# A change to a kernel

A Trainium2 kernel in raw Bass. Each change is traced through the code before it is run; then its result is given, and at the end why.

## The inputs

From the reference program:

~~~python
D_MODEL = 1024
BATCH = 1
SEQ = 512
DEPTH = 1
CHUNK = 64
N_MEM = 256
EPS = 1e-6
A_HEADS = 16
A_KV_HEADS = 2
A_HEAD_DIM = 64
A_GROUP = A_HEADS // A_KV_HEADS
WINDOW = 128
WIN_CHUNKS = WINDOW // CHUNK
KEY_SPAN = WIN_CHUNKS * CHUNK
REL_BUCKETS = 32
REL_MAX_DIST = WINDOW
X_HEADS = 4
X_HEAD_DIM = 128
POOL_WINDOWS = (2, 4, 8, 16)
POOL_GROUPS = len(POOL_WINDOWS)
POOL_GROUP_DIM = 128
POOL_WIDTH = POOL_GROUPS * POOL_GROUP_DIM
N_BRANCH = 3
D_FF = -(-8 * D_MODEL // 768) * 256
A_Q = A_HEADS * A_HEAD_DIM
A_KV = A_KV_HEADS * A_HEAD_DIM
X_Q = X_HEADS * X_HEAD_DIM
IN_COLS = A_Q + 2 * A_KV + X_Q + POOL_WIDTH + N_BRANCH * D_MODEL
kernel_name = "hybrid_swa_sink_pool_memxattn_block"
_drawn_inputs = setup_inputs
def setup_inputs(seed: int = 0) -> dict:
    key = jax.random.key(seed)
    ks = jax.random.split(key, 24)
    f32 = jnp.float32
    def nrm(k, shape, fan_in):
        return jax.random.normal(k, shape, f32) * (fan_in ** -0.5)
    def gain(k, shape):
        return jnp.ones(shape, f32) + 0.02 * jax.random.normal(k, shape, f32)
    L = DEPTH
    return {
        "x": jax.random.normal(ks[0], (BATCH, SEQ, D_MODEL), f32),
        "mem": jax.random.normal(ks[1], (BATCH, N_MEM, D_MODEL), f32),
        "norm_mix_pre": gain(ks[2], (L, D_MODEL)),
        "norm_mix_post": gain(ks[3], (L, D_MODEL)),
        "norm_mem": gain(ks[4], (L, D_MODEL)),
        "w_in": nrm(ks[5], (L, D_MODEL, IN_COLS), D_MODEL),
        "rel_bias": 0.1 * jax.random.normal(ks[6], (REL_BUCKETS, A_HEADS), f32),
        "attn_sinks": 0.5 * jax.random.normal(ks[7], (L, A_HEADS), f32),
        "w_mem_kv": nrm(ks[8], (L, D_MODEL, 2 * X_Q), D_MODEL),
        "w_pool_map": nrm(ks[9], (L, POOL_GROUPS, POOL_GROUP_DIM, POOL_GROUP_DIM), POOL_GROUP_DIM),
        "pool_scale": gain(ks[10], (L, POOL_WIDTH)),
        "w_branch_a": nrm(ks[11], (L, A_Q, D_MODEL), A_Q),
        "w_branch_x": nrm(ks[12], (L, X_Q, D_MODEL), X_Q),
        "w_branch_p": nrm(ks[13], (L, POOL_WIDTH, D_MODEL), POOL_WIDTH),
        "w_out": nrm(ks[14], (L, D_MODEL, D_MODEL), D_MODEL),
        "norm_ffn_pre": gain(ks[15], (L, D_MODEL)),
        "norm_ffn_post": gain(ks[16], (L, D_MODEL)),
        "w_ffn_gate": nrm(ks[17], (L, D_MODEL, D_FF), D_MODEL),
        "w_ffn_up": nrm(ks[18], (L, D_MODEL, D_FF), D_MODEL),
        "w_ffn_down": nrm(ks[19], (L, D_FF, D_MODEL), D_FF),
    }
def setup_inputs(seed=0):
    import zlib
    import numpy as np
    out = dict(_drawn_inputs(seed))
    spreads = {}
    factors = {'norm_mix_pre': 3.073,
     'norm_mix_post': 3.653,
     'norm_mem': 8.0,
     'rel_bias': 14.997,
     'attn_sinks': 64.0,
     'pool_scale': 9.841,
     'norm_ffn_pre': 3.447,
     'norm_ffn_post': 51.976}
    for name, (base, spread) in spreads.items():
        noise = np.random.default_rng([zlib.crc32(name.encode()), seed]).standard_normal(out[name].shape)
        drawn = base * np.exp(spread * noise) if base else spread * noise
        out[name] = __import__('jax').numpy.asarray(drawn.astype(out[name].dtype))
    for name, factor in factors.items():
        out[name] = (out[name] * factor).astype(out[name].dtype)
    return out
~~~

## The kernel

This version passes the check below. Parts that the changes do not touch are left out, as marked.

~~~python
import math
from contextlib import ExitStack
import numpy as np
import concourse.bass as bass
from concourse import mybir
F32 = mybir.dt.float32
F32R = mybir.dt.float32r
BF16 = mybir.dt.bfloat16
ALU = mybir.AluOpType
ACT = mybir.ActivationFunctionType
AX_X = mybir.AxisListType.X
P = 128
SEQ, D, N_MEM = 512, 1024, 256
TT, MT, KT = SEQ // P, N_MEM // P, D // P
# ... lines 15 to 21 left out
D_FF = 2816
FT = D_FF // P
# ... lines 24 to 37 left out
BLOCK_K = 4
BATCH = 7
K0 = 4 * BLOCK_K
PAIRS = FT // 2 - 1
# ... lines 42 to 58 left out
def products():
    return [("P1", "A11", "B11", "A"), ("P2", "A12", "B21", "B"), ("P6", "S2", "T2", "A"), ("P5", "S1", "T1", "C"),
            ("P7", "S3", "T3", "A"), ("P4", "A22", "T4", "D"), ("P3", "S4", "B22", "C")]
def down_products():
    return [("A11", "W11", "C21", True), ("A12", "W21", "C11", True), ("S1", "W11", "C22", True), ("S2", "W11", "C21", False),
            ("S3", "W12", "C21", False), ("S4", "W22", "C12", False), ("A22", "W21", "C21", False)]
def plan():
# ... lines 66 to 87 left out
    stream += [("down", k) for k in range(K0, FT)]
    return steps, stream
def encoder_block(nc, x, x_t, mem_t, g_mix_pre, g_mix_post, g_mem, w_in, rel_bias, sinks, w_mem_kv, w_pool_map,
# ... lines 91 to 130 left out
    x_in = sb("x_in", 128, [P, TT, D])
# ... lines 132 to 134 left out
    x_diag = sb("x_diag", 170, [P, TT, P])
# ... lines 136 to 150 left out
    x1 = sb("x1", 128, [P, TT, D])
    g_post_b = sb("g_post_b", 144, [P, D])
    h2 = {}
    for i, b in enumerate(("B11", "B21", "B12", "B22")):
        h2[b] = [sb(f"{b}_{part}", 148 + 8 * i + 4 * m, [P, 4, 2 * P], F32R) for m, part in enumerate(("hi", "lo"))]
    for i, b in enumerate(("T1", "T2", "T3", "T4")):
        h2[b] = [sb(f"{b}_{part}", 40 + 8 * i + 4 * m, [P, 4, 2 * P], F32R) for m, part in enumerate(("hi", "lo"))]
    y = [sb(f"y{i}", 180 + 4 * i, [P, D]) for i in range(2)]
    g_ffn_pre_b = sb("g_ffn_pre_b", 188, [P, D])
    f = sb("f", 84, [P, FT, SEQ])
# ... lines 161 to 164 left out
    op_slot = [[sb(f"op{i}_{part}", a, [P, 4, 2 * P], F32R) for a, part in zip(at, ("hi", "lo"))]
# ... lines 166 to 168 left out
    y_post = [sb(f"y_post{i}", 32 + 4 * i, [P, D]) for i in range(2)]
    w_block = {b: sb(b, a, [P, BLOCK_K, 512]) for b, a in (("W11", 148), ("W21", 156), ("W22", 172), ("W12", 180))}
    s_sum = {b: sb(b, a, [P, BLOCK_K, 2 * P]) for b, a in (("S1", 188), ("S2", 164), ("S4", 168))}
# ... lines 172 to 177 left out
    down_at, WD_SLOT = [196, 180, 172], (0, 1, 2, 0, 1, 2)
    wd_hi = [sb(f"wd_hi{k}", a, [P, D], F32R) for k, a in enumerate(down_at)]
    wd_lo = [sb(f"wd_lo{k}", a + 4, [P, D], F32R) for k, a in enumerate(down_at)]
    down_f_at, DF_SLOT = [20, 164, 168, 188], (0, 1, 2, 0, 3, 1)
    df_hi = [sb(f"df_hi{k}", a, [P, SEQ], F32R) for k, a in enumerate(down_f_at)]
    df_lo = [sb(f"df_lo{k}", a + 2, [P, SEQ], F32R) for k, a in enumerate(down_f_at)]
    w_map = sb("w_map", 204, [P, 4, P])
    square1 = sb("square1", 204, [P, D], BF16)
    ident = sb("ident", 206, [P, P])
    ones = sb("ones", 196, [P, P])
    small_at = [206.5]
    def small(name, shape):
        t = sb(name, small_at[0], shape)
        small_at[0] += 32 * math.ceil(4 * int(np.prod(shape[1:])) / 32) / KB
        return t
    sink = small("sink", [P, GROUPS, 4])
    scale_p = small("scale_p", [P, 4])
    inv_count = small("inv_count", [P, PAD])
# ... lines 196 to 202 stand in the diff
    neg_max = small("neg_max", [P, 8])
    sink_gap = small("sink_gap", [P, 8])
    row_sum = small("row_sum", [P, 8])
    denom = small("denom", [P, 8])
    inv_denom = small("inv_denom", [P, 8])
# ... lines 208 to 214 stand in the diff
        def bk(i):
            return pair[i // 2][:, i % 2, :]
        def row_bank(t, h):
            return bk(2 * PAIR_OF[t] + h)
        scores, turned = pair[2], pair[3]
        O_BANK, OUTER_BANK = 3, {"k": 4, "v": 5, "mem_sum": 7}
        bank_of, bank_before = [], {}
        for n, t in enumerate(tiles):
            if t[0] == "mem":
# ... lines 224 to 241 left out
        x_loaded = [sem(f"x_loaded{i}") for i in range(TT)]
        xT_loaded = [sem(f"xT_loaded{i}") for i in range(4)]
        x_diag_ready, x_scaled, x_row_ready = (sem(n) for n in ("x_diag_ready", "x_scaled", "x_row_ready"))
        x_again = [sem(f"x_again{i}") for i in range(TT)]
# ... lines 246 to 255 left out
        squares_summed, rstd_ready = sem("squares_summed"), sem("rstd_ready")
# ... lines 257 to 264 left out
        out_full, rows_gained, x1_ready = sem("out_full"), sem("rows_gained"), sem("x1_ready")
# ... lines 266 to 268 left out
        block_in = {b: sem(f"{b}_in") for b in ("A11", "A12", "A21", "A22")}
# ... lines 270 to 275 left out
        sums_made, c2_full = sem("sums_made"), sem("c2_full")
        down_used, down_full, result_ready, stored = (sem(n) for n in ("down_used", "down_full", "result_ready", "stored"))
# ... lines 278 to 310 left out
        def split_at(s):
# ... lines 312 to 318 left out
            return wd_hi[WD_SLOT[n - K0]][:, :], wd_lo[WD_SLOT[n - K0]][:, :]
        def wait_split_free(eng, s):
# ... lines 321 to 330 left out
            elif kind == "ffn" and n == 3:
                eng.wait_ge(out_full, TT)
            elif kind == "down":
                i = n - K0
                if i == 0:
                    eng.wait_ge(blocks_out, 4 * PAIRS)
                elif i == 3:
                    eng.wait_ge(down_used, 1)
                else:
                    eng.wait_ge(blocks_split, block_number({1: 4, 2: 5, 4: BATCH + 4, 5: BATCH + 5}[i], 2))
# ... lines 341 to 351 left out
        def block_sources(q):
            g, m = divmod(q, BATCH)
            a, w = down_products()[m][:2]
            return [f_block(a, g), w_block[w][:, 0:2, :], w_block[w][:, 2:4, :]]
        def block_bank(name, r):
            return row_bank(2 * (int(name[1]) - 1) + r, int(name[2]) - 1)
# ... lines 358 to 366 left out
        def split_lo(eng, s):
            eng.wait_ge(weights_hi, s + 1)
            hi, lo = split_at(s)
            eng.tensor_tensor(lo, raw_view(s), hi.bitcast(F32), ALU.subtract).then_inc(weights_split, 1)
# ... lines 371 to 418 left out
        def _(sp):
# ... lines 420 to 464 left out
            for t in range(TT):
# ... lines 466 to 483 left out
            for t in range(TT):
                sp.dma_start(x1[:, t, :], x[P * t:P * t + P, :]).then_inc(x_again[t], 16)
            sp.dma_start(g_post_b[:, :], row_bcast(g_mix_post)).then_inc(gain_loaded["post"], 16)
# ... lines 487 to 496 left out
            load_block("A12", 1)
# ... lines 498 to 500 left out
            with sp.Fori(2, PAIRS + 1) as j:
# ... lines 502 to 505 left out
                load_block("A12", j)
# ... lines 507 to 509 left out
            sp.dma_start(g_post_b[:, :], row_bcast(g_ffn_post)).then_inc(gain_loaded["ffn_post"], 16)
# ... lines 511 to 518 left out
            first_down = at_stream[("down", K0)] // 2
# ... lines 520 to 531 left out
            sp.wait_ge(down_used, 2)
            load_w_block("W12", 1)
            sp.wait_ge(down_used, 3)
            load_w_block("W22", 1)
            for t in range(TT):
# ... lines 537 to 540 left out
            sp.wait_ge(stored, 32 * TT)
        @block.gpsimd
        def _(pool):
# ... lines 544 to 551 left out
                               pattern=[[-1, P]], channel_multiplier=1).then_inc(consts_ready, 1)
            pool.memset(k_dup[:, :, 0:CHUNK], 0.0).then_inc(pads_ready, 1)
            pool.memset(vT[:, 0:CHUNK], 0.0).then_inc(pads_ready, 1)
            pool.wait_ge(consts_ready, PAD + 2)
            chain = [1]
            def link(ins):
                chain[0] += 1
                ins.then_inc(pool_chain, 1)
                pool.wait_ge(pool_chain, chain[0])
            def inverse_rms(n):
# ... lines 562 to 570 stand in the diff
                inverse_rms(n)
            pool.wait_ge(tile_merged, merged_no[("mem_sum", 0)])
            for m in range(MT):
                c = NORM_MEM + m
                pool.tensor_tensor(rstd[:, c:c + 1], meansq[:, c:c + 1], minus_half[:, :], ALU.pow).then_inc(mem_rstd_ready, 1)
            pool.wait_ge(rows_turned, E_V - KT)
            for i in range(4):
                pool.memset(pooled[i][:, 0:PAD], 0.0).then_inc(pads_ready, 1)
            pool.wait_ge(pads_ready, 6)
            for g, w in enumerate(POOL_WINDOWS):
# ... lines 581 to 587 left out
                while d < w:
                    nxt = pooled[2 + n % 2]
                    link(pool.tensor_tensor(nxt[:, PAD:], cur[:, PAD:], cur[:, PAD - d:PAD + SEQ - d], ALU.add))
                    cur, d, n = nxt, 2 * d, n + 1
                diff = pooled[2 + n % 2]
                link(pool.tensor_scalar(diff[:, PAD:], cur[:, PAD:], 1.0 / w, 0.0, ALU.mult, ALU.add))
                link(pool.tensor_tensor(diff[:, PAD:PAD + w - 1], cur[:, PAD:PAD + w - 1], inv_count[:, 0:w - 1], ALU.mult))
                pool.tensor_tensor(diff[:, PAD:], diff[:, PAD:], src[:, PAD:], ALU.subtract).then_inc(pool_diff_ready, 1)
            for n in range(NORM_MIX, NORM_POST):
                inverse_rms(n)
            pool.wait_ge(out_full, TT)
            pool.wait_ge(rows_turned, E_V - KT + 2 * TT)
            pool.wait_ge(turned_split, E_V + 4)
            for h in range(2):
                pool.tensor_tensor(plain[f"B{h + 1}1"][:, :, P:2 * P], h2_at(1, h, True).bitcast(F32),
                                   h2_at(1, h, False).bitcast(F32), ALU.add).then_inc(plain_ready, 1)
            pool.wait_ge(f_ready, 2 * BLOCK_K)
            for n, (out_, a, op, b) in enumerate((("S1", "A21", ALU.add, "A22"), ("S3", "A11", ALU.subtract, "A21"),
                                                  ("S2", "S1", ALU.subtract, "A11"), ("S4", "A12", ALU.subtract, "S2"))):
# ... lines 607 to 610 left out
            for n in range(NORM_POST, NORM_POST + TT):
# ... lines 612 to 615 left out
        def _(act):
# ... lines 617 to 624 left out
            def mean_square(src, n, scratch, h=0):
                c = norm_part[n] + h
                act.activation(scratch, src, ACT.Square, scale=1.0 / math.sqrt(D),
                               accum_out=part_meansq[:, c:c + 1]).then_inc(squares_summed, 1)
                act.wait_ge(squares_summed, c + 1)
# ... lines 630 to 689 left out
            for s in range(NS):
# ... lines 691 to 715 left out
                if s == X_SQUARES:
                    for t in range(TT):
                        act.wait_ge(x_loaded[t], 16)
                        mean_square(x_in[:, t, :], NORM_X + t, square0[:, :])
# ... lines 720 to 729 left out
            def h2_hi(t):
                for h in range(2):
                    act.wait_ge(rows_turned, E_V - KT + 2 * t + h + 1)
                    act.activation(h2_at(t, h, True), as4(row_bank(t, h)), ACT.Copy)\
                        .then_inc(turned_hi, 1)
            def plain_copy(t, signal=plain_ready):
                act.wait_ge(out_full, TT)
                for h in range(2):
                    act.wait_ge(turned_split, E_V + 2 * t + h + 1)
                    act.activation(plain[f"B{h + 1}{t // 2 + 1}"][:, :, P * (t % 2):P * (t % 2) + P], as4(row_bank(t, h)),
# ... lines 740 to 744 left out
            for t in range(TT):
# ... lines 746 to 748 left out
                for h in range(2):
                    mean_square(row_bank(t, h), NORM_MIX + 2 * t, square1[:, 0:512], h)
                if t == TT - 1:
                    plain_copy(2, plain_saved)
                act.wait_ge(x1_ready, t + 1)
                mean_square(x1[:, t, :], NORM_MIX + 2 * t + 1, square1[:, :])
# ... lines 755 to 772 left out
            def down_f_hi(k):
                i = k - K0
                if i == 0:
                    act.wait_ge(product_done, OPS * PAIRS)
                elif i == 3:
                    act.wait_ge(down_used, 1)
                else:
                    act.wait_ge(blocks_split, block_number({1: 3, 2: 5, 4: BATCH + 2, 5: BATCH + 3}[i], 0))
                if i >= 4:
                    act.wait_ge(sums_made, 2 * i - 6)
                act.wait_ge(f_ready, k + 1)
                act.activation(df_hi[DF_SLOT[i]][:, :], f[:, k, :], ACT.Copy).then_inc(f_hi_done, 1)
            def block_hi(q, piece):
                g, m = divmod(q, BATCH)
# ... lines 787 to 793 left out
                if piece == 0 and a[0] == "S":
                    if g == 0:
                        act.wait_ge(s_made, {"S1": 1, "S2": 3, "S3": 2, "S4": 4}[a])
                    else:
                        act.wait_ge(sums_made, int(a[1]))
                elif piece == 0 and g == 1:
                    act.wait_ge(f_ready, K0)
# ... lines 801 to 817 left out
            h2_hi(TT - 1)
            plain_copy(TT - 1)
# ... lines 820 to 864 left out
            down_tile_hi(K0)
# ... lines 866 to 880 left out
            down_tile_hi(K0 + 1)
            down_tile_hi(K0 + 2)
            whole_operand(BATCH)
            whole_operand(BATCH + 1)
            down_tile_hi(K0 + 3)
            act.wait_ge(c2_full, 1)
            act.wait_ge(f_ready, FT)
# ... lines 888 to 890 left out
            whole_operand(BATCH + 2)
            act.wait_ge(rows_added, 4)
            for r in range(2):
                copy_row(u_odd, "C21", BATCH, r)
            for m in (3, 4):
                whole_operand(BATCH + m)
            act.wait_ge(rows_added, 6)
            for r in range(2):
                copy_row(p_five, "C22", BATCH + 2, r)
            act.wait_ge(v_made, 1)
            for r in range(2):
                copy_row(u_two, "C21", BATCH + 3, r)
            whole_operand(BATCH + 5)
            act.wait_ge(rows_added, 8)
            copy_row(u_odd, "C21", BATCH + 4, 0)
            block_hi(BATCH + 6, 0)
            block_hi(BATCH + 6, 1)
            copy_row(u_odd, "C21", BATCH + 4, 1)
            block_hi(BATCH + 6, 2)
# ... lines 910 to 918 stand in the diff
            def link(ins):
                chain[0] += 1
                ins.then_inc(vec_chain, 1)
                dve.wait_ge(vec_chain, chain[0])
            def norm_rows(dst, src, n, gain):
                dve.wait_ge(rstd_ready, n + 1)
                dve.scalar_tensor_tensor(out=dst, in0=src, scalar=rstd[:, n:n + 1], in1=gain, op0=ALU.mult,
                                         op1=ALU.mult).then_inc(rows_normed, 1)
            def x_lo(e):
                dve.wait_ge(turned_hi, e + 1)
                dve.scalar_tensor_tensor(out=turned_at(e, False), in0=xT_in[:, e, :], scalar=g_pre_c[:, e:e + 1],
                                         in1=turned_at(e, True).bitcast(F32), op0=ALU.mult, op1=ALU.subtract)\
                   .then_inc(turned_split, 1)
            def scaled_take(t):
# ... lines 933 to 936 left out
                if kind == "k":
                    dve.wait_ge(pads_ready, 2)
                    for g in range(GROUPS):
                        for half in range(2):
                            ins = dve.tensor_tensor(k_dup[64 * half:64 * half + 64, g, CHUNK:],
                                                    src[64 * g:64 * g + 64, :], row[64 * g:64 * g + 64, :], ALU.mult)
# ... lines 943 to 962 left out
                dve.tensor_tensor(dst, src, row, ALU.mult).then_inc(tile_copied, 1)
# ... lines 964 to 967 left out
            def maxima(u):
                kind, a, b = unit_of(u)
                if u == 0:
# ... lines 971 to 973 left out
                    link(dve.tensor_copy(bias[:, :, :, :].rearrange("p g a k -> p (g a) k"), back))
# ... lines 975 to 980 left out
                if kind == "a":
                    for c in range(2):
                        if b == 0 and c == 0:
                            for i in range(2):
                                ins = dve.scalar_tensor_tensor(
                                    out=probs[:, 2 * i:2 * i + 2, CHUNK:],
                                    in0=scores[:, i, 0:2 * KEYS].rearrange("p (b k) -> p b k", b=2)[:, :, CHUNK:],
                                    scalar=A_SCALE, in1=bias[:, a, 2 * i:2 * i + 2, CHUNK:], op0=ALU.mult, op1=ALU.add)
                            ins.then_inc(scores_read, 1)
                            continue
                        dve.scalar_tensor_tensor(out=probs[:, 4 * c:4 * c + 4, :].rearrange("p (a b) k -> p a (b k)", a=2),
                                                 in0=scores[:, :, 2 * KEYS * c:2 * KEYS * c + 2 * KEYS], scalar=A_SCALE,
                                                 in1=bias[:, a, :, :].rearrange("p (a b) k -> p a (b k)", a=2),
                                                 op0=ALU.mult, op1=ALU.add).then_inc(scores_read, 1)
# ... lines 995 to 998 left out
                    link(dve.tensor_reduce(row_max[:, :], probs[:, :, :], AX_X, ALU.max))
                    link(dve.tensor_tensor(heads(row_max), heads(row_max), sinks_of, ALU.max))
                    dve.tensor_tensor(heads(sink_gap), sinks_of, heads(row_max), ALU.subtract)
                    dve.tensor_scalar(neg_max[:, :], row_max[:, :], -1.0, None, ALU.mult).then_inc(neg_max_ready, 1)
                else:
                    link(dve.tensor_reduce(row_max[:, 0:4].rearrange("p (a b) -> p a b", a=2),
                                           scores[:, :, :].rearrange("p a (b k) -> p a b k", b=2), AX_X, ALU.max))
                    dve.tensor_scalar(neg_max[:, 0:4], row_max[:, 0:4], -HD_SCALE, None, ALU.mult)\
                       .then_inc(neg_max_ready, 1)
            def normalise(u):
                kind, a, b = unit_of(u)
                dve.wait_ge(exps_done, u + 1)
                if kind == "a":
                    link(dve.tensor_tensor(denom[:, :], row_sum[:, :], sink_gap[:, :], ALU.add))
                    link(dve.reciprocal(inv_denom[:, :], denom[:, :]))
                    v, n, w = probs[:, :, :], 8, KEYS
                else:
                    link(dve.reciprocal(inv_denom[:, 0:4], row_sum[:, 0:4]))
                    v, n, w = probs[:, :, :].rearrange("p (t m) k -> p t (m k)", t=4), 4, N_MEM
                dve.tensor_tensor(v, v, inv_denom[:, 0:n].unsqueeze(2).to_broadcast([P, n, w]), ALU.mult)\
                   .then_inc(probs_ready, 1)
            def o_lo(u):
                dve.wait_ge(o_hi_done, u + 1)
                dve.tensor_tensor(o_at(u, False), o_psum(u), o_at(u, True).bitcast(F32), ALU.subtract)\
                   .then_inc(o_split, 1)
            def map_lo(g):
                dve.wait_ge(map_hi_done, g + 1)
                dve.scalar_tensor_tensor(out=op_lo[:, g, :], in0=bk(bank_of[tile_no[("map", g)]]), scalar=scale_p[:, g:g + 1],
                                         in1=op_hi[:, g, :].bitcast(F32), op0=ALU.mult, op1=ALU.subtract)\
                   .then_inc(tile_merged, 1)
            def merge(t):
# ... lines 1030 to 1038 left out
                dve.tensor_tensor(dst[:, :], bk(bank_of[n]), gate, ALU.mult).then_inc(tile_merged, 1)
                dve.wait_ge(tile_merged, merged_no[t])
                if kind != "a":
                    ins = dve.tensor_tensor(mixed[j % 2][:, :], mixed[j % 2][:, :], part[:, :], ALU.add)
                    if kind == "p":
                        link(ins)
                    else:
                        ins.then_inc(mixed_ready, 1)
            def merged_lo(j):
                dve.wait_ge(mrg_hi_done, j + 1)
                dve.tensor_tensor(mrg_lo[:, j, :], mixed[j % 2][:, :], mrg_hi[:, j, :].bitcast(F32), ALU.subtract)\
                   .then_inc(mrg_split, 1)
                dve.wait_ge(mrg_split, j + 1)
            def mem_evicted(t):
# ... lines 1053 to 1057 left out
                dve.tensor_scalar(meansq[:, c:c + MT], src[:, 0:MT], 1.0, EPS, ALU.mult, ALU.add).then_inc(tile_merged, 1)
                dve.wait_ge(mem_rows_out, 2 * MT)
                for m in range(MT):
                    dve.wait_ge(mem_rstd_ready, m + 1)
                    for rows in (as4(mk_rows[:, m, :]), mv[:, m, :, :]):
                        dve.tensor_scalar(rows, rows, rstd[:, c + m:c + m + 1], None, ALU.mult).then_inc(mem_scaled, 1)
            def mem_sum_of_squares():
                for h in range(2):
                    dve.wait_ge(mem_squared, h + 1)
                for n in (4, 2, 1):
                    ins = dve.tensor_tensor(mem_sq[:, 0:n, :], mem_sq[:, 0:n, :], mem_sq[:, n:2 * n, :], ALU.add)
                    if n > 1:
                        link(ins)
                    else:
                        ins.then_inc(mem_summed, 1)
            def mem_lo_of(k):
                dve.wait_ge(mem_hi_done, k + 1)
                dve.scalar_tensor_tensor(out=memT_lo[:, k, :], in0=memT_in[:, k, :], scalar=g_mem_c[:, k:k + 1],
                                         in1=memT_hi[:, k, :].bitcast(F32), op0=ALU.mult, op1=ALU.subtract)\
# ... lines 1077 to 1081 left out
            for k in range(2):
                mem_lo_of(k)
                hi, lo = split_at(k)
                for h, (hi_done, number, signal) in enumerate(((half_hi[k], 1, half_split[k]), (weights_hi, k + 1, weights_split))):
                    dve.wait_ge(hi_done, number)
                    cols = slice(4 * h, 4 * h + 4)
                    dve.tensor_tensor(lo[:, cols, :], raw_view(k)[:, cols, :], hi[:, cols, :].bitcast(F32), ALU.subtract)\
# ... lines 1089 to 1091 left out
            for s in range(NS):
# ... lines 1093 to 1110 left out
                if s == X_SQUARES:
                    for t in range(TT):
                        dve.wait_ge(rstd_ready, NORM_X + t + 1)
                        dve.tensor_scalar(x_diag[:, t, :], ident[:, :], rstd[:, NORM_X + t:NORM_X + t + 1], None, ALU.mult)\
# ... lines 1115 to 1124 left out
                    scaled_take(("v", 0))
                if s >= 1:
                    for t in steps[s - 1]:
                        if t in copied_no and t[0] not in ("k", "v"):
                            scaled_take(t)
                        if t[0] == "map":
                            map_lo(t[1])
                        elif t[0] in "axp":
                            merge(t)
                        elif t in merged_no:
                            mem_evicted(t)
                if s == MEM_SUM - 1:
                    mem_sum_of_squares()
                if s == 1:
                    dve.wait_ge(rel_loaded, 16)
                    ranges = bucket_ranges()
                    for n, (a, b, bucket) in enumerate(ranges):
                        ins = dve.tensor_copy(rel_row[:, a:b], relT[:, bucket:bucket + 1].to_broadcast([A_HEADS, b - a]))
                        if n == len(ranges) - 1:
                            ins = dve.memset(rel_row[:, b:192], 0.0)
                    ins.then_inc(rel_built, 1)
                if s == MEM_TURNS + 1:
                    for e in range(E_X, E_V):
                        dve.wait_ge(rows_turned, e + 1 - KT)
                        if e < E_MV:
                            m = e - E_X
                            ins = dve.tensor_copy(mk[:, :, P * m:P * m + P], as4(bk(4 + e % 4)))
                        else:
                            ins = dve.tensor_copy(v_c[:, 4 * (e - E_MV):4 * (e - E_MV) + 4, :], as4(bk(4 + e % 4)))
                        ins.then_inc(turned_split, 1)
            for t in steps[NS - 1]:
                merge(t)
            for j in (KT - 2, KT - 1):
                merged_lo(j)
            def gained(t, h, n, number, y=y):
                dve.wait_ge(squares_summed, norm_part[n] + h + 1)
# ... lines 1161 to 1166 stand in the diff
            def h2_lo(t):
                for h in range(2):
                    dve.wait_ge(turned_hi, E_X + 2 * t + h + 1)
                    dve.tensor_tensor(h2_at(t, h, False), as4(row_bank(t, h)), h2_at(t, h, True).bitcast(F32),
                                      ALU.subtract).then_inc(turned_split, 1)
            while done < at_stream[("ffn", 0)]:
                split_lo(dve, done)
                done += 1
            dve.wait_ge(gain_loaded["post"], 16)
            dve.wait_ge(gain_loaded["ffn_pre"], 16)
            for t in range(TT):
# ... lines 1178 to 1182 left out
                for h in range(2):
                    gained(t, h, NORM_MIX + 2 * t, 2 * t + h + 1)
                dve.wait_ge(rstd_ready, NORM_MIX + 2 * t + 1)
                add_rows(t, NORM_MIX + 2 * t, 0, D).then_inc(x1_ready, 1)
# ... lines 1187 to 1189 left out
                norm_rows(y[t % 2][:, :], x1[:, t, :], NORM_MIX + 2 * t + 1, g_ffn_pre_b[:, :])
            def operand_lo(j, m):
                hi, lo = op_slot[m % 4]
                dve.wait_ge(ops_hi, op_number(j, m))
                dve.tensor_tensor(lo[:, :, :], op_source(m), hi[:, :, :].bitcast(F32), ALU.subtract).then_inc(ops_split, 1)
            def weight_sum(j, n, first=False):
                out_, a, op, b = (("S1", "A21", ALU.add, "A22"), ("S2", "S1", ALU.subtract, "A11"),
                                  ("S3", "A11", ALU.subtract, "A21"), ("S4", "A12", ALU.subtract, "S2"))[n - 1]
# ... lines 1198 to 1207 left out
            def t_sum(t, a, b, number):
                dve.wait_ge(plain_ready, number)
                dve.tensor_tensor(plain[t][:, :, :], plain[a][:, :, :], plain[b][:, :, :], ALU.subtract)\
                   .then_inc(plain_ready, 1)
            def t_lo(b, number):
                hi, lo = h2[b]
                dve.wait_ge(t_hi_done, number)
                dve.tensor_tensor(lo[:, :, :], plain[b][:, :, :], hi[:, :, :].bitcast(F32), ALU.subtract).then_inc(t_split, 1)
            def first_f(i):
                dve.wait_ge(silu_ready, i + 1)
                dve.tensor_tensor(f[:, i, :], gate_out[:, i, :], bk(i), ALU.mult).then_inc(f_ready, 1)
            def block_out(dst, half, bank, u):
                dve.tensor_tensor(dst[:, :, 2 * P * half:2 * P * half + 2 * P], both(bank), kept[u][:, :, :], ALU.add)\
                   .then_inc(blocks_out, 1)
            def f_out(j):
                dve.wait_ge(silu_done, j)
                dve.tensor_tensor(f_pair(j), up_out[:, :, :], gate_out[:, :, :], ALU.mult).then_inc(f_ready, 2)
            def down_f_lo(k):
                i = k - K0
                dve.wait_ge(f_hi_done, i + 1)
                dve.tensor_tensor(df_lo[DF_SLOT[i]][:, :], f[:, k, :], df_hi[DF_SLOT[i]][:, :].bitcast(F32), ALU.subtract)\
                   .then_inc(f_split, 1)
            def block_lo(q, piece):
                dve.wait_ge(blocks_hi, block_number(q, piece))
                dve.tensor_tensor(block_parts(q, False)[piece], block_sources(q)[piece],
                                  block_parts(q, True)[piece].bitcast(F32), ALU.subtract).then_inc(blocks_split, 1)
            def w_diff(dst, a, b):
                dve.tensor_tensor(w_block[dst][:, :, :], w_block[a][:, :, :], w_block[b][:, :, :], ALU.subtract)\
                   .then_inc(t_made, 1)
            def add_row(bank, r, src):
                dve.tensor_tensor(block_bank(bank, r), block_bank(bank, r), src[:, r, :], ALU.add).then_inc(rows_added, 1)
            split_lo(dve, done)
            done += 1
            h2_lo(TT - 1)
# ... lines 1242 to 1296 left out
            def operand_split(q):
                for piece in range(3):
                    block_lo(q, piece)
# ... lines 1300 to 1302 left out
            def f_sum(out_, a, op, b):
                dve.tensor_tensor(f_block(out_, 1), f_block(a, 1), f_block(b, 1), op).then_inc(sums_made, 1)
            operand_split(1)
            down_tile_lo(K0)
            dve.wait_ge(block_loaded["W12"], 16)
            w_diff("W11", "W12", "W11")
            operand_split(2)
# ... lines 1310 to 1312 left out
            operand_split(3)
# ... lines 1314 to 1319 left out
            operand_split(4)
            operand_split(5)
            dve.wait_ge(blocks_split, block_number(3, 2))
            w_diff("W21", "W21", "W11")
            operand_split(6)
# ... lines 1325 to 1327 left out
            dve.tensor_tensor(p_five[:, :, :], p_five[:, :, :], u_two[:, :, :], ALU.add).then_inc(v_made, 1)
# ... lines 1329 to 1332 left out
            down_tile_lo(K0 + 1)
            dve.wait_ge(blocks_out, 4 * PAIRS)
            f_out(PAIRS)
            down_tile_lo(K0 + 2)
            operand_split(BATCH)
            dve.wait_ge(f_ready, K0)
            dve.wait_ge(s_made, 3)
            dve.wait_ge(blocks_split, block_number(2, 0))
            f_sum("S1", "A21", ALU.add, "A22")
            operand_split(BATCH + 1)
            down_tile_lo(K0 + 3)
            dve.wait_ge(down_used, 2)
            dve.wait_ge(sums_made, 1)
            f_sum("S2", "S1", ALU.subtract, "A11")
            f_sum("S3", "A11", ALU.subtract, "A21")
            dve.wait_ge(block_loaded["W12"], 32)
            dve.wait_ge(blocks_split, block_number(BATCH, 2))
            w_diff("W11", "W12", "W11")
            operand_split(BATCH + 2)
            dve.wait_ge(block_loaded["W22"], 32)
            dve.wait_ge(blocks_split, block_number(BATCH + 2, 2))
            w_diff("W11", "W22", "W11")
            operand_split(BATCH + 3)
            dve.wait_ge(t_made, 6)
# ... lines 1357 to 1370 stand in the diff
            down_tile_lo(K0 + 5)
            dve.wait_ge(u_copied, 18)
            dve.tensor_tensor(p_five[:, :, :], p_five[:, :, :], u_two[:, :, :], ALU.add).then_inc(v_made, 1)
            dve.wait_ge(v_made, 2)
            dve.wait_ge(rows_done, 2 * (BATCH + 5) + 2)
            for r in range(2):
                add_row("C12", r, p_five)
            dve.wait_ge(u_copied, 20)
            for r in range(2):
                add_row("C22", r, u_odd)
            for r in range(2):
                dve.wait_ge(rows_added, 11 + r)
                add_row("C22", r, c22_kept)
            dve.wait_ge(rows_done, 2 * (BATCH + 6) + 2)
            for r in range(2):
                add_row("C21", r, c21_kept)
            dve.wait_ge(rows_added, 16)
            dve.wait_ge(gain_loaded["ffn_post"], 16)
# ... lines 1389 to 1396 stand in the diff
        @block.tensor
        def _(pe):
            def three(dst, whi, wlo, xhi, xlo, first, last, swap=False, onto=False):
                pairs = [(whi, xhi), (whi, xlo), (wlo, xhi)]
                if swap:
                    pairs = [(xhi, whi), (xhi, wlo), (xlo, whi)]
                for n, (a, b) in enumerate(pairs):
                    ins = pe.matmul(dst, a, b, start=first and n == 0, stop=last and n == 2,
                                    skip_group_check=onto)
                return ins
# ... lines 1407 to 1410 left out
            def tile(t, s, midway=None):
# ... lines 1412 to 1447 left out
                for k in ks:
# ... lines 1449 to 1451 left out
                    ins = three(dst, whi[:, k, :], wlo[:, k, :], xhi[:, kx, :], xlo[:, kx, :],
# ... lines 1453 to 1456 left out
            def mem_row(k):
                def part(m, h):
                    cols = slice(4 * h, 4 * h + 4)
                    whi, wlo = (w[k % 3][:, cols, :].rearrange("p a c -> p (a c)") for w in (w_hi, w_lo))
                    return three(mem_bank(m, h), whi, wlo, memT_hi[:, k, P * m:P * m + P], memT_lo[:, k, P * m:P * m + P],
                                 k == 0, k == KT - 1, swap=True)
# ... lines 1463 to 1476 left out
            def unit_scores(u):
# ... lines 1478 to 1484 left out
                if kind == "a":
                    pe.wait_ge(tile_copied, copied_no[("q", 4 * a + 3)])
                    for n in range(8):
                        c, j, half = n // 4, n // 2 % 2, n % 2
                        pr, lo = 2 * half + j, 64 * half
                        at, ch = KEYS * (2 * c + pr % 2), 2 * b + c
                        ins = pe.matmul(scores[:, pr // 2, at:at + KEYS],
                                        q[lo:lo + 64, 2 * a + pr % 2, ch, :, :].rearrange("p j t -> p (j t)"),
                                        k_dup[lo:lo + 64, a, CHUNK * ch:CHUNK * ch + KEYS], start=True, stop=True)
# ... lines 1494 to 1535 left out
            for s in range(KT, NS):
# ... lines 1537 to 1544 left out
                if s == X_SCALE:
                    for t in range(TT):
# ... lines 1547 to 1565 left out
            def turn_h2(t):
                pe.wait_ge(rows_normed, t + 1)
                for h in range(2):
                    turn_to(row_bank(t, h), y[t % 2][:, 512 * h:512 * h + 512])
            for t in range(TT):
                if t == 1:
                    pe.wait_ge(tile_merged, merged_no[tiles[-1]])
                for k in range(KT):
# ... lines 1574 to 1576 left out
                    for h in range(2):
                        ins = three(row_bank(t, h), wo_hi[k][:, 512 * h:512 * h + 512], wo_lo[k][:, 512 * h:512 * h + 512],
                                    mrg_hi[:, k, P * t:P * t + P], mrg_lo[:, k, P * t:P * t + P],
                                    k == 0, k == KT - 1, swap=True)
# ... lines 1581 to 1583 left out
            def ffn_part(e, half):
                for k in range(KT):
                    xhi, xlo = h2[f"B{k // 4 + 1}{half + 1}"]
                    ins = three(bk(e)[:, 2 * P * half:2 * P * half + 2 * P], w_hi[e][:, k, :], w_lo[e][:, k, :],
                                xhi[:, k % 4, :], xlo[:, k % 4, :], k == 0, k == KT - 1)
                return ins
            for i in range(4):
                if i == 3:
                    turn_h2(TT - 1)
# ... lines 1593 to 1600 left out
            def product(j, m, first):
# ... lines 1602 to 1623 left out
                for i in range(2):
                    for k in range(4):
                        ins = three(both(bank)[:, i, :], whi[:, k, P * i:P * i + P],
                                    wlo[:, k, P * i:P * i + P], xhi[:, k, :], xlo[:, k, :],
                                    fresh and k == 0, k == 3, onto=not fresh)
# ... lines 1629 to 1634 left out
            def block_product(q):
                g, m = divmod(q, BATCH)
# ... lines 1637 to 1639 left out
                for r in range(2):
# ... lines 1641 to 1644 left out
                    if q == BATCH and r == 0:
                        pe.wait_ge(u_copied, 10)
                    if q == BATCH + 2 and r == 0:
                        pe.wait_ge(u_copied, 12)
                    if m == 3 and r == 0:
                        pe.wait_ge(u_copied, 12 * g + 2)
                    if m == 4:
                        pe.wait_ge(u_copied, 12 * g + 5 + r)
                    if m == 6:
                        pe.wait_ge(u_copied, 12 * g + 7 + r)
                    for k in range(BLOCK_K):
                        if r == 0 and k % 2 == 0:
                            pe.wait_ge(blocks_split, block_number(q, 1 + k // 2))
                        ins = three(block_bank(bank, r), bw_hi[q % 2][:, k, :], bw_lo[q % 2][:, k, :],
# ... lines 1659 to 1664 stand in the diff
                for h in halves:
                    first = i == 0 and t < 2 and h == 1
                    ins = three(row_bank(t, h), wd_hi[w][:, 512 * h:512 * h + 512], wd_lo[w][:, 512 * h:512 * h + 512],
                                df_hi[x][:, P * t:P * t + P], df_lo[x][:, P * t:P * t + P],
                                first, i in (0, 2, 3) or k == FT - 1, swap=True, onto=not first)
                return ins
            def down_ready(k):
                pe.wait_ge(weights_split, at_stream[("down", k)] + 1)
                pe.wait_ge(f_split, k - K0 + 1)
            def first_rows(k):
# ... lines 1675 to 1680 left out
            first_rows(K0)
            for m in range(2, BATCH):
                block_product(m)
            pe.wait_ge(rows_added, 4)
            for t in (2, 3):
                ins = down(t, K0)
            ins.then_inc(down_used, 1)
            down_ready(K0 + 1)
            pe.wait_ge(rows_added, 6)
            for t in range(TT):
                ins = down(t, K0 + 1)
            ins.then_inc(down_used, 1)
            down_ready(K0 + 2)
            for t in (2, 3):
                ins = down(t, K0 + 2)
            ins.then_inc(c2_full, 1)
            for t in range(2):
                ins = down(t, K0 + 2)
            ins.then_inc(down_used, 1)
            block_product(BATCH)
            block_product(BATCH + 1)
            first_rows(K0 + 3)
# ... lines 1703 to 1709 stand in the diff
                            if k == K0 + 4:
                                pe.wait_ge(rows_added, 8)
                        if t == 0 and h == 1 and k == K0 + 4:
                            pe.wait_ge(rows_added, 10)
                        if t == 2 and h == 0 and k == K0 + 3:
# ... lines 1715 to 1720 stand in the diff
def kernel(**inputs):
    import concourse.bacc as bacc
    from concourse.bass_utils import run_bass_kernel_spmd
    nc = bacc.Bacc("TRN2", target_bir_lowering=False, num_devices=1)
    arrays, args = {}, []
    for name in _INS:
        a = np.ascontiguousarray(inputs[name])
        if name != "rel_bias":
            a = a[0]
# ... lines 1730 to 1749 left out
~~~

## The check

Each version is built for the chip and then run in the instruction-level simulator with its race detector on. The run must end, and the outputs must be finite and agree with the reference within bounds. A version can fail by a data race, a semaphore race, a deadlock, NaN or inf, wrong values, a read of memory that it has not written, or a refusal by the build. The simulator fills memory that was never written with NaN and refuses most reads of bytes that still belong to an earlier tile.

## Change 1, to the kernel above

~~~diff
--- before.py
+++ after.py
@@ -196,7 +196,7 @@
     minus_half, warm = small("minus_half", [P, 1]), small("warm", [P, 1])
     inv_d, g_mem_c = small("inv_d", [P, 1]), small("g_mem_c", [P, KT])
     g_pre_c = small("g_pre_c", [P, KT])
-    part_meansq = small("part_meansq", [P, 26])
+    part_meansq = small("part_meansq", [P, 28])
     meansq = small("meansq", [P, 20])
     rstd = small("rstd", [P, 20])
     row_max = small("row_max", [P, 8])
@@ -208,7 +208,7 @@
     assert small_at[0] <= 207.8
     rel_dram = nc.dram_tensor("rel_scratch", [A_HEADS, 192], F32, kind="Internal").ap()
     NORM_X, NORM_MIX, NORM_POST, NORM_MEM = 0, TT, 3 * TT, 4 * TT
-    norm_parts = [1] * NORM_MIX + [2, 1] * TT + [2] * TT
+    norm_parts = [1] * NORM_MIX + [2, 1] * TT + [2] * (TT - 1) + [3]
     norm_part = [sum(norm_parts[:n]) for n in range(len(norm_parts))]
     with ExitStack() as ctx:
         pair = [ctx.enter_context(nc.psum_tensor(f"pair{i}", [P, 2, SEQ], F32)) for i in range(4)]
@@ -562,9 +562,9 @@
                 c = norm_part[n]
                 pool.wait_ge(squares_summed, c + 1)
                 link(pool.tensor_scalar(meansq[:, n:n + 1], part_meansq[:, c:c + 1], 1.0, EPS, ALU.mult, ALU.add))
-                if norm_parts[n] == 2:
-                    pool.wait_ge(squares_summed, c + 2)
-                    link(pool.tensor_tensor(meansq[:, n:n + 1], meansq[:, n:n + 1], part_meansq[:, c + 1:c + 2], ALU.add))
+                for i in range(1, norm_parts[n]):
+                    pool.wait_ge(squares_summed, c + i + 1)
+                    link(pool.tensor_tensor(meansq[:, n:n + 1], meansq[:, n:n + 1], part_meansq[:, c + i:c + i + 1], ALU.add))
                 pool.tensor_tensor(rstd[:, n:n + 1], meansq[:, n:n + 1], minus_half[:, :], ALU.pow)\
                     .then_inc(rstd_ready, 1)
             for n in range(TT):
@@ -910,9 +910,12 @@
             down_tile_hi(K0 + 4)
             down_tile_hi(K0 + 5)
             for t in range(TT):
-                for h in range(2):
+                for h in range(1 if t == TT - 1 else 2):
                     act.wait_ge(down_full, 2 * t + h + 1)
                     mean_square(row_bank(t, h), NORM_POST + t, square1[:, 0:512], h)
+            for i in range(2):
+                act.wait_ge(down_full, 2 * TT + i)
+                mean_square(row_bank(TT - 1, 1)[:, 256 * i:256 * i + 256], NORM_POST + TT - 1, square1[:, 0:256], 1 + i)
         @block.vector
         def _(dve):
             chain = [0]
@@ -1161,6 +1164,12 @@
                 dve.tensor_tensor(y[t % 2][:, 512 * h:512 * h + 512], row_bank(t, h),
                                   g_post_b[:, 512 * h:512 * h + 512], ALU.mult).then_inc(rows_gained, 1)
                 dve.wait_ge(rows_gained, number)
+            def gained_quarter(i):
+                t, n, lo = TT - 1, NORM_POST + TT - 1, 512 + 256 * i
+                dve.wait_ge(squares_summed, norm_part[n] + 2 + i)
+                dve.tensor_tensor(y_post[t % 2][:, lo:lo + 256], row_bank(t, 1)[:, 256 * i:256 * i + 256],
+                                  g_post_b[:, lo:lo + 256], ALU.mult).then_inc(rows_gained, 1)
+                dve.wait_ge(rows_gained, 4 * TT + i)
             def add_rows(t, n, lo, hi, y=y):
                 return dve.scalar_tensor_tensor(out=x1[:, t, lo:hi], in0=y[t % 2][:, lo:hi], scalar=rstd[:, n:n + 1],
                                                 in1=x1[:, t, lo:hi], op0=ALU.mult, op1=ALU.add)
@@ -1357,14 +1366,14 @@
             w_diff("W12", "W22", "W12")
             dve.wait_ge(blocks_split, block_number(BATCH + 3, 2))
             w_diff("W21", "W21", "W11")
+            dve.wait_ge(down_used, 3)
+            dve.wait_ge(sums_made, 2)
+            f_sum("S4", "A12", ALU.subtract, "S2")
+            operand_split(BATCH + 4)
             dve.wait_ge(filler_done, 2)
             dve.wait_ge(u_copied, 14)
             for r in range(2):
                 add_row("C11", r, u_odd)
-            dve.wait_ge(down_used, 3)
-            dve.wait_ge(sums_made, 2)
-            f_sum("S4", "A12", ALU.subtract, "S2")
-            operand_split(BATCH + 4)
             operand_split(BATCH + 5)
             operand_split(BATCH + 6)
             down_tile_lo(K0 + 4)
@@ -1389,8 +1398,11 @@
             for t in range(TT):
                 if t >= 2:
                     dve.wait_ge(result_ready, 2 * t - 2)
-                for h in range(2):
+                for h in range(1 if t == TT - 1 else 2):
                     gained(t, h, NORM_POST + t, 2 * TT + 2 * t + h + 1, y_post)
+                if t == TT - 1:
+                    for i in range(2):
+                        gained_quarter(i)
                 dve.wait_ge(rstd_ready, NORM_POST + t + 1)
                 for h in range(2):
                     add_rows(t, NORM_POST + t, 512 * h, 512 * h + 512, y_post).then_inc(result_ready, 1)
@@ -1659,6 +1671,12 @@
                                     ba_hi[q % 2][:, k, P * r:P * r + P], ba_lo[q % 2][:, k, P * r:P * r + P],
                                     fresh and k == 0, k == BLOCK_K - 1, swap=True, onto=not fresh)
                     ins.then_inc(rows_done, 1)
+            def down_quarter(k, i):
+                w, x, lo = WD_SLOT[k - K0], DF_SLOT[k - K0], 512 + 256 * i
+                t = TT - 1
+                return three(row_bank(t, 1)[:, 256 * i:256 * i + 256], wd_hi[w][:, lo:lo + 256], wd_lo[w][:, lo:lo + 256],
+                             df_hi[x][:, P * t:P * t + P], df_lo[x][:, P * t:P * t + P],
+                             False, k == FT - 1, swap=True, onto=True)
             def down(t, k, halves=(0, 1)):
                 i = k - K0
                 w, x = WD_SLOT[i], DF_SLOT[i]
@@ -1703,7 +1721,7 @@
             for m in range(2, BATCH):
                 block_product(BATCH + m)
             for t in range(TT):
-                for h in range(2):
+                for h in range(1 if t == TT - 1 else 2):
                     for k in range(K0 + 4 if t < 2 else K0 + 3, FT):
                         if t == 0 and h == 0:
                             down_ready(k)
@@ -1715,6 +1733,10 @@
                             pe.wait_ge(rows_added, 16)
                         ins = down(t, k, (h,))
                     ins.then_inc(down_full, 1)
+            for i in range(2):
+                for k in range(K0 + 3, FT):
+                    ins = down_quarter(k, i)
+                ins.then_inc(down_full, 1)
 _INS = ["x", "mem", "norm_mix_pre", "norm_mix_post", "norm_mem", "w_in", "rel_bias", "attn_sinks", "w_mem_kv",
         "w_pool_map", "pool_scale", "w_branch_a", "w_branch_x", "w_branch_p", "w_out", "norm_ffn_pre",
         "norm_ffn_post", "w_ffn_gate", "w_ffn_up", "w_ffn_down"]
~~~

### Trace

1. The hunks, in order.
   - `part_meansq` grows from 26 to 28 columns.
   - `norm_parts` ends in `[2] * (TT - 1) + [3]`.
   - `inverse_rms` on Pool loops over the parts after the first.
   - ACT: the last row tile's h=1 is squared in two quarters of `row_bank(3, 1)`, columns 0:256 and 256:512, after `down_full` 8 and 9.
   - DVE: new `gained_quarter`.
   - DVE: the C11 adds move below `f_sum("S4", ...)` and `operand_split(BATCH + 4)`.
   - DVE: the final loop uses `gained` for h=0 and the quarters for t=3.
   - PE: new `down_quarter`; the final loop drops (t=3, h=1), and two quarters follow, each raising `down_full`.

2. Space and columns. 26 columns are 104 bytes and 28 are 112; `small` rounds both to 128 bytes, so nothing after it moves. `norm_part`: four ones, then four of [2,1], place NORM_POST=12 at column 16. n=12,13,14 start at 16, 18, 20 and n=15 at 22, with parts 22, 23, 24. The total is 25, below 28.

3. Does Pool sum the right parts? For n=15 the first `tensor_scalar` uses column 22 after `squares_summed` 23. i=1 waits 24 and adds column 23; i=2 waits 25 and adds column 24. Each in-place add is passed to `link`, so Pool waits on `pool_chain` before the next. For one or two parts the loop gives the old behaviour. EPS enters once. ACT writes column 22+0, then 22+1+i, each with `scale=1/sqrt(D)`, so the three sums cover 512+256+256 columns. This closes.

4. Counters at the tail.
   - `down_full`: t=0..2 give 6, (3,0) gives 7, the quarters 8 and 9. ACT waits `2 * TT + i` = 8, 9.
   - `squares_summed`: `gained_quarter(0)` waits 22+2=24, `gained_quarter(1)` waits 25, the values after columns 23 and 24.
   - `rows_gained`: (3,0) waits 8+6+1=15; the quarters wait 16 and 17, `4 * TT + i`.
   - `result_ready` is unchanged, two per tile, and `stored` is unaffected.
   
   All match.

5. The moved C11 adds. Could the order now deadlock? The adds produce `rows_added` 7 and 8: the later printed adds are eight, ending at 16. Waiters for 8 are ACT before `copy_row(u_odd, "C21", BATCH + 4, 0)` and PE before its final K0+4 work. DVE now first does S4, needing `down_used` 3, raised by PE before `block_product(BATCH)`, and `operand_split(BATCH + 4)`, needing `blocks_hi` from ACT's `whole_operand(BATCH + 4)`. ACT runs that one before its waits for `rows_added` 6 and 8. Its S3 source needs `sums_made` 3, already issued. ACT's `whole_operand(BATCH + 5)` needs S4, which now comes earlier. No printed cycle arises.

6. Does the move expose `u_odd` or the bank? ACT's next write of `u_odd` is behind `rows_added` 8, so the delayed adds still read the old contents. PE's next printed use of C11 in the final loop is behind `rows_added` 8. The waits `filler_done` 2 and `u_copied` 14 travelled with the adds. S4's own waits travelled with it. The lines that raise `filler_done` are left out, but the wait is unchanged. This piece holds on the printed lines.

7. The values of `down_quarter`. The output is [P, 256] in one bank at columns 256·i. The weights are `wd[..., 512+256i : 768+256i]`, the other operand `df[:, 384:512]`. With k = K0+3..FT-1, three k's run, as `down(3, k, (1,))` did. `start` is False throughout, so no bits are cleared, and earlier matmuls in the bank leave the has_written bits set; accumulation onto the added rows holds. The wait for `rows_added` 16 stands at (t=2, h=0) on the same queue, before the quarters. `down_ready` also ran at t=0. The arithmetic is right.

8. Which engines hold bank `row_bank(3, 1)` while the quarters run? PE issues quarter 0: nine matmuls on columns 0:256, the last raising `down_full` to 8. PE then goes straight on, with no wait, to nine matmuls on columns 256:512 of the same bank, all 128 partitions. ACT at `wait_ge(down_full, 8)` starts `mean_square(row_bank(TT - 1, 1)[:, 0:256], ...)`. ACT needs only `down_full` 8, so its read and PE's writes for quarter 1 are unordered. Is that allowed because the columns are disjoint? The Trainium skill's PSUM page says no: any two engines on one bank and 32-partition quadrant at once raise PSUM_COLLISION, even at disjoint columns, and semaphores must guard by bank.

9. Does some other line order them? PE has no wait on `squares_summed` or any ACT signal after (3,0). ACT's preceding work is the square of (3,0) after `down_full` 7, while PE does quarter 0; nothing delays ACT until 9. In the old code, by contrast, `down_full` 8 came after the last matmul of that bank, so the read had the bank to itself. The overlap is thus the intended schedule.

10. The second pairing on that bank. `gained_quarter(0)` on DVE waits `squares_summed` 24 and reads columns 0:256, while ACT, needing only `down_full` 9, reads columns 256:512. Nothing orders these either; the same page counts a ScalarE read beside a VectorE read as a collision. DVE may also meet PE's remaining writes of quarter 1. In the old order DVE's read of the bank waited for ACT's only read of it.

11. Weighing. The counters, the sums and the moved adds hold on printed lines. The remaining fault is bank sharing: PE writes quarter 1 of `row_bank(3, 1)` while ACT, then DVE, read quarter 0, with no semaphore keeping them apart. The bytes are disjoint, so only a bank-level check objects; the check counts bank conflicts as data races. The forecast is a PSUM bank conflict at the tail, with the remaining doubt being whether the detector works by bank or by bytes.

Verdict before the run: it fails with a data race (chance of passing: 25 in 100).

### Result

The version failed with a data race.

~~~text
PsumBankConflict: PSUM bank conflict (core 0): Activation READ(pair3) and the earlier PE WRITE(pair3) both use PSUM bank 7, partitions 0-31, and nothing orders them: the earlier instruction is PE instruction #4341 and engine Activation is only synchronized with PE instructions through #4332.
Prior Instruction I-6205 :  PE Matmult out=[dt.float32@pair3_set+768:[[1024, 128], [1, 256]]] in=[dt.float32r@wd_hi2_186_set+768:[[1024, 128], [1, 256]], dt.float32r@df_lo1_195_set+384:[[512, 128], [1, 128]]] start_tensor_calc=False stop_tensor_calc=True tile_size=(128, 128) tile_position=(0, 0)  update:S[down_full]++1
Current Instruction I-1565 : ACT Activation wait:S[down_full]>=8 out=[dt.bfloat16@square1_199_set:[[1024, 128], [1, 256]], dt.float32@part_meansq_210_set+23:[[28, 128], [1, 1]]] in=[dt.float32@pair3_set+512:[[1024, 128], [1, 256]], 0, 0.03125, 0] func=ActivationFunctionType.Square  update:S[squares_summed]++1
~~~

## Why change 1 failed

Another version passed the same check. Against the failing version (the hunks that bear on the fault; 4 others are left out):

~~~diff
--- before.py
+++ after.py
@@ -910,12 +910,9 @@
             down_tile_hi(K0 + 4)
             down_tile_hi(K0 + 5)
             for t in range(TT):
-                for h in range(1 if t == TT - 1 else 2):
+                for h in range(2):
                     act.wait_ge(down_full, 2 * t + h + 1)
                     mean_square(row_bank(t, h), NORM_POST + t, square1[:, 0:512], h)
-            for i in range(2):
-                act.wait_ge(down_full, 2 * TT + i)
-                mean_square(row_bank(TT - 1, 1)[:, 256 * i:256 * i + 256], NORM_POST + TT - 1, square1[:, 0:256], 1 + i)
         @block.vector
         def _(dve):
             chain = [0]
@@ -1164,12 +1161,6 @@
                 dve.tensor_tensor(y[t % 2][:, 512 * h:512 * h + 512], row_bank(t, h),
                                   g_post_b[:, 512 * h:512 * h + 512], ALU.mult).then_inc(rows_gained, 1)
                 dve.wait_ge(rows_gained, number)
-            def gained_quarter(i):
-                t, n, lo = TT - 1, NORM_POST + TT - 1, 512 + 256 * i
-                dve.wait_ge(squares_summed, norm_part[n] + 2 + i)
-                dve.tensor_tensor(y_post[t % 2][:, lo:lo + 256], row_bank(t, 1)[:, 256 * i:256 * i + 256],
-                                  g_post_b[:, lo:lo + 256], ALU.mult).then_inc(rows_gained, 1)
-                dve.wait_ge(rows_gained, 4 * TT + i)
             def add_rows(t, n, lo, hi, y=y):
                 return dve.scalar_tensor_tensor(out=x1[:, t, lo:hi], in0=y[t % 2][:, lo:hi], scalar=rstd[:, n:n + 1],
                                                 in1=x1[:, t, lo:hi], op0=ALU.mult, op1=ALU.add)
@@ -1398,11 +1389,8 @@
             for t in range(TT):
                 if t >= 2:
                     dve.wait_ge(result_ready, 2 * t - 2)
-                for h in range(1 if t == TT - 1 else 2):
+                for h in range(2):
                     gained(t, h, NORM_POST + t, 2 * TT + 2 * t + h + 1, y_post)
-                if t == TT - 1:
-                    for i in range(2):
-                        gained_quarter(i)
                 dve.wait_ge(rstd_ready, NORM_POST + t + 1)
                 for h in range(2):
                     add_rows(t, NORM_POST + t, 512 * h, 512 * h + 512, y_post).then_inc(result_ready, 1)
@@ -1671,12 +1659,6 @@
                                     ba_hi[q % 2][:, k, P * r:P * r + P], ba_lo[q % 2][:, k, P * r:P * r + P],
                                     fresh and k == 0, k == BLOCK_K - 1, swap=True, onto=not fresh)
                     ins.then_inc(rows_done, 1)
-            def down_quarter(k, i):
-                w, x, lo = WD_SLOT[k - K0], DF_SLOT[k - K0], 512 + 256 * i
-                t = TT - 1
-                return three(row_bank(t, 1)[:, 256 * i:256 * i + 256], wd_hi[w][:, lo:lo + 256], wd_lo[w][:, lo:lo + 256],
-                             df_hi[x][:, P * t:P * t + P], df_lo[x][:, P * t:P * t + P],
-                             False, k == FT - 1, swap=True, onto=True)
             def down(t, k, halves=(0, 1)):
                 i = k - K0
                 w, x = WD_SLOT[i], DF_SLOT[i]
@@ -1721,7 +1703,7 @@
             for m in range(2, BATCH):
                 block_product(BATCH + m)
             for t in range(TT):
-                for h in range(1 if t == TT - 1 else 2):
+                for h in range(2):
                     for k in range(K0 + 4 if t < 2 else K0 + 3, FT):
                         if t == 0 and h == 0:
                             down_ready(k)
@@ -1733,10 +1715,6 @@
                             pe.wait_ge(rows_added, 16)
                         ins = down(t, k, (h,))
                     ins.then_inc(down_full, 1)
-            for i in range(2):
-                for k in range(K0 + 3, FT):
-                    ins = down_quarter(k, i)
-                ins.then_inc(down_full, 1)
 _INS = ["x", "mem", "norm_mix_pre", "norm_mix_post", "norm_mem", "w_in", "rel_bias", "attn_sinks", "w_mem_kv",
         "w_pool_map", "pool_scale", "w_branch_a", "w_branch_x", "w_branch_p", "w_out", "norm_ffn_pre",
         "norm_ffn_post", "w_ffn_gate", "w_ffn_up", "w_ffn_down"]
~~~

`down_quarter` splits the last tile's h=1 into two column halves of one bank, `row_bank(TT - 1, 1)`, bank 7. PE runs nine matmuls on columns 0:256, the last raising `down_full` to 8, then without a wait nine more on 256:512. ACT needs only `act.wait_ge(down_full, 2 * TT + i)`, 8 for i=0, before reading 0:256. So it is ordered through PE #4332, while #4341, nine later, is the closing matmul of the second half (`pair3_set+768`), against ACT's read at `pair3_set+512`. The bytes are disjoint. The message's rule is bank and partitions, and the PSUM page agrees: two engines on one bank × quadrant collide at any columns.

The repair drops `down_quarter`, its loop and the ACT quarters. (3, 1) is again one full-bank group and `down_full` reaches 8 after its last matmul, so ACT reads a bank PE has finished with. This is a cure: both accesses are ordered. Removing `gained_quarter` also takes away the second pairing, ACT's read of 256:512 beside DVE's read of 0:256 (not run): `gained` again waits for ACT's only read of that bank.

A chip would be harmed if the accesses overlap in time: the page reports PSUM_COLLISION, status 1004 and wrong data read.

The trace in hindsight. The forecast was right, by the right cause. Step 8 decided it: `down_full` 8 releases ACT while PE writes the other half of the bank; step 9 showed no other line ordering them. Recounted: `part_meansq` column 23, nine matmuls per quarter and the wait for 8 agree with the message; the wait for 9 is not in it. Step 11's doubt, "whether the detector works by bank or by bytes", is settled: by bank. Step 10's pairing of ACT with DVE is not named by the message and was not run on its own. Steps 5 and 6 on the moved C11 adds leaned on left-out lines for `filler_done`; the printed hunks do not show whether the passing version keeps the move, so its pass does not settle them.

To carry over. When a result in one PSUM bank is split by columns so that a reader can start earlier, check whether the writer's next part lands in the same bank and quadrants: disjoint columns do not separate two engines there.
